# A change to a kernel

A Trainium2 kernel in raw Bass. Each change is traced through the code before it is run; then its result is given, and at the end why.

## The inputs

From the reference program:

~~~python
D_MODEL = 1024
BATCH = 1
SEQ = 512
DEPTH = 2
DEC_BATCH = 1
DEC_SEQ = 32
PAST_LEN = 512
CHUNK = 64
N_MIXERS = 2
N_GLA = (DEPTH + 1) // 2
N_DIFF = DEPTH // 2
GLA_HEADS = 4
GLA_DK = D_MODEL // 2 // GLA_HEADS
GLA_DV = D_MODEL // GLA_HEADS
GLA_RANK = 16
GLA_TAU = 16.0
GLA_IN = 2 * GLA_HEADS * GLA_DK + 2 * GLA_HEADS * GLA_DV + GLA_RANK
DIFF_HEADS = D_MODEL // 128
DIFF_HD = 64
DIFF_DV = 2 * DIFF_HD
DIFF_IN = DIFF_HEADS * (4 * DIFF_HD + DIFF_DV)
Q_BLOCK = 128
D_FF = 2816
CONV_W = 3
EPS = 1e-6
kernel_name = 'hybrid_gla_diffattn_convffn_stream_step'
~~~

The reference program's inputs, by name, type and shape:

~~~text
x_prompt: float32 [1, 512, 1024]
x_sample: float32 [1, 32, 1024]
state_gla: float32 [1, 1, 4, 128, 256]
cache_diff_k: float32 [1, 1, 512, 8, 2, 64]
cache_diff_v: float32 [1, 1, 512, 8, 128]
state_ffn_conv: float32 [2, 1, 2, 5632]
c_prompt: float32 [1, 1024]
c_sample: float32 [1, 1024]
norm_mix: float32 [2, 1024]
norm_ffn: float32 [2, 1024]
w_ada: float32 [2, 1024, 6144]
b_ada: float32 [2, 6144]
gla_w_in: float32 [1, 1024, 3088]
gla_w_alpha: float32 [1, 16, 512]
gla_b_alpha: float32 [1, 512]
gla_norm: float32 [1, 256]
gla_w_out: float32 [1, 1024, 1024]
diff_w_in: float32 [1, 1024, 3072]
diff_q_norm: float32 [1, 64]
diff_k_norm: float32 [1, 64]
diff_lambda: float32 [1, 4, 64]
diff_norm: float32 [1, 128]
diff_w_out: float32 [1, 1024, 1024]
ffn_w_in: float32 [2, 1024, 5632]
ffn_conv_w: float32 [2, 3, 5632]
ffn_conv_b: float32 [2, 5632]
ffn_w_out: float32 [2, 2816, 1024]
~~~

## The kernel

This version passes the check below. Parts that the changes do not touch are left out, as marked.

~~~python
import math
from contextlib import ExitStack
import concourse.bass as bass
from concourse import mybir
F32 = mybir.dt.float32
F32R = mybir.dt.float32r
BF16 = mybir.dt.bfloat16
U32 = mybir.dt.uint32
ALU = mybir.AluOpType
ACT = mybir.ActivationFunctionType
AX_X = mybir.AxisListType.X
P = 128
# ... lines 13 to 15 left out
BC = 256
D = 1024
KT = D // P
# ... lines 19 to 43 left out
FFN_ORDER = [("up", 0), ("up", 1), ("down", 0), ("up", 2), ("down", 1), ("up", 3), ("down", 2), ("down", 3)]
NADA = 6 * D // BC
LNEXP = "natural_log_exp_and_others"
ADA_ORDER = [(0, b) for b in range(8)] + [(0, b) for b in range(8, NADA)] + [(1, b) for b in range(NADA)]
GLA_RIDERS, FFN_RIDERS, LAST_RIDERS = list(range(8, 20)), list(range(20, 44)), list(range(44, 48))
# ... lines 49 to 51 left out
DC = D + 1
# ... lines 53 to 57 left out
for _name, _k in [("c", 2 * KT), ("norm_g", 4 * KT), ("b_ada", DEPTH * 6 * KT), ("gla_g", 2), ("d_gain", 1), ("q_gain", 1), ("k_gain", 1),
                  ("conv", 6 * DEPTH * 2 * FT)]:
    VEC[_name] = (_n, _k)
# ... lines 61 to 65 left out
for _name, _k in [("ident", P), ("sel", 2), ("cmask", P), ("bones", P), ("selm", 2 * TS), ("fold", TS), ("smask", TS), ("isc0", 1), ("isc1", 1)]:
    CST[_name] = (_n, _k)
# ... lines 68 to 70 left out
def ffn_blocks(l):
    out = []
    for kind, c in FFN_ORDER:
        out += [(kind, l, c, b) for b in range(CH[c] if kind == "up" else D // BC)]
    return out
def stream_blocks():
    out = [("qk", 0), ("v", 0), ("qk", 1), ("v", 1), ("r", 0), ("qk", 2), ("v", 2), ("r", 1), ("qk", 3), ("v", 3), ("r", 2), ("r", 3)]
    out += [("gout", b) for b in range(4)] + ffn_blocks(0)
    for p in range(NPAIR):
        out += [("dk", p), ("dq", p), ("dv", p)]
    return out + [("doutA", b) for b in range(4)] + [("doutB", 0)] + ffn_blocks(1)
BL = stream_blocks()
BN = {name: n for n, name in enumerate(BL)}
NB = len(BL)
ROW_KINDS = ("v", "dv")
ROW_BLOCKS = [n for n, name in enumerate(BL) if name[0] in ROW_KINDS]
RAW_FREED = {i: BN[("dk", 0)] if BL[n] == ("dv", 0) else ROW_BLOCKS[i - 1] for i, n in enumerate(ROW_BLOCKS) if i}
# ... lines 88 to 96 stand in the diff
PAIR_BANKS = [0, 1, 2, 3, 7, 6, 0, 1]
block_kt = lambda n: CH[BL[n][2]] if BL[n][0] == "down" else KA if BL[n][0] == "doutA" else KT
UNITS = []
for _b, _name in enumerate(BL):
    if _name[0] in ROW_KINDS:
# ... lines 102 to 110 stand in the diff
def unit_at(name, t, half):
    return BU[BN[name]][2 * t + half]
def place_units():
    bank, prev = [], []
    last, counts, small = {}, {True: 0, False: 0}, 0
    for u, (n, t, half) in enumerate(UNITS):
        kind = BL[n][0]
        if BL[n] in PAIRED:
            at = u - FIRST_U[BN[next(a for a, z in PAIRS if BL[n] in (a, z))]]
            b = at % 4 if kind in ("gout", "down") else PAIR_BANKS[at]
        elif kind == "up" and BL[n][2:] == (0, 2):
            b = (4, 5, 7, 6)[u - FIRST_U[n]]
        elif BL[n] in KMAJOR:
            b = u - FIRST_U[n]
# ... lines 125 to 130 stand in the diff
        prev.append(last.get(b))
        last[b] = u
    evac_no = [0] * len(UNITS)
    for n, name in enumerate(BL):
        if name[0] == "up" and name in PAIRED:
# ... lines 136 to 142 stand in the diff
        for u in us:
            on_act = BL[UNITS[u][0]][0] in ACT_KINDS
            counts[on_act] += 1
            evac_no[u] = counts[on_act]
# ... lines 147 to 159 stand in the diff
            low_prev.append(low_prev[n - 1])
        else:
            if n in ON_THIRD:
                hi.append((2, 0))
# ... lines 164 to 168 left out
            low.append((ring, 0))
            low_prev.append(low_last.get(ring))
            ring = (ring + 1) % 3
        hi_last[hi[n][0]] = n
        low_last[low[n][0]] = n
# ... lines 174 to 187 stand in the diff
    n = first + sum(len(pieces[w]) for w in pieces if w < which)
    return n + 1 + next(i for i, p in enumerate(pieces[which]) if p in ((m, half), (m, None)))
sq_at = lambda which, m, half: piece_count(KT, NORM_PIECES, which, m, half)
acc_at = lambda which, m, half: piece_count(KT // 2, ACC_PIECES, which, m, half)
sums_at = lambda which, half: 2 * which + half
# ... lines 193 to 198 stand in the diff
    return 6 + i % 2, 0, 6 + i % 2, BC
RIDER_AT = [rider_place(i) for i in range(NPRO)]
GLA_FILL = [
# ... lines 202 to 218 left out
DOUT_B = list(range(FIRST_U[BN[("doutB", 0)]], LAST_U[BN[("doutB", 0)]] + 1))
TAIL_A = 4
def diff_fill(p):
    us = block_units(("dv", p))[2:]
    if p + 1 < NPAIR:
        us = us + block_units(("dk", p + 1)) + block_units(("dq", p + 1)) + block_units(("dv", p + 1))[:2]
        steps = DIFF_STEPS
    else:
        us = us + DOUT_A[:-TAIL_A]
# ... lines 228 to 230 left out
class Steps:
    def __init__(self, eng, sem):
        self.eng, self.sem, self.n = eng, sem, 0
    def then(self, ins):
        self.n += 1
        ins.then_inc(self.sem, 1)
        self.eng.wait_ge(self.sem, self.n)
def hybrid_stream_step(nc, A, O):
    ctx = ExitStack()
    with ctx:
        def sb(name, shape, dt=F32, c=ctx):
            return c.enter_context(nc.sbuf_tensor(name, shape, dt))
        def sem(name):
            return ctx.enter_context(nc.semaphore(name))
# ... lines 245 to 345 left out
        pr = a_raw[:, :, 0:D].rearrange("p s (c n) -> p s c n", c=2)
# ... lines 347 to 349 left out
        def low_cols(t, n, c0, c1):
            slot, at = LOW_AT[n]
# ... lines 352 to 356 left out
        c_gla = [a_part[:, :, :].rearrange("p a b -> p (a b)"), sq_flat[:, 0:D]]
        prod_gla = oT[:, KT - 2:KT, :].rearrange("p k t -> p (k t)")[:, 0:D]
# ... lines 359 to 363 left out
        first_half, second_half = slice(0, KT * BC // 2), slice(KT * BC // 2, KT * BC)
        score_bank = lambda gu: 2 + 2 * (gu % 2)
        vec_in, cst_in, conv_in, masks_in = sem("vec_in"), sem("cst_in"), sem("conv_in"), sem("masks_in")
# ... lines 367 to 373 stand in the diff
        aw_in, gla_in, lam_loaded = sem("aw_in"), sem("gla_in"), sem("lam_loaded")
        s_in = [sem("s_in%d" % i) for i in range(2)]
        kc_in = [sem("kc_in%d" % i) for i in range(2)]
        out_done = sem("out_done")
        s_stored = [sem("s_stored%d" % i) for i in range(2)]
        k_stored = [sem("k_stored%d" % i) for i in range(2)]
        v_stored = [sem("v_stored%d" % i) for i in range(2)]
        nc_stored = sem("nc_stored")
        w_hi_ok, w_lo_ok = sem("w_hi_ok"), sem("w_lo_ok")
        unit_done, evac_a, evac_d = sem("unit_done"), sem("evac_a"), sem("evac_d")
        const_ok, smp_ok, warm_ok = sem("const_ok"), sem("smp_ok"), sem("warm_ok")
        c_zero, c_ok = sem("c_zero"), sem("c_ok")
        ada_mm_ok, ada_part_ok, ada_sel_ok, ada_ok = sem("ada_mm_ok"), sem("ada_part_ok"), sem("ada_sel_ok"), sem("ada_ok")
        sq_ok, acc_ok, sums_ok, rstd_ok = sem("sq_ok"), sem("acc_ok"), sem("sums_ok"), sem("rstd_ok")
        xs_ok, h_hi_ok, h_ok = sem("xs_ok"), sem("h_hi_ok"), sem("h_ok")
        dve_step, act_step = sem("dve_step"), sem("act_step")
        aw_hi_ok, aw_ok, alow_ok, al_one, alT_ok, att_zero = (sem(x) for x in ("aw_hi_ok", "aw_ok", "alow_ok", "al_one", "alT_ok", "att_zero"))
        logit_ok, lsp_ok, logit_out, b_ok, exp_ok, qkd_ok = (sem(x) for x in (
            "logit_ok", "lsp_ok", "logit_out", "b_ok", "exp_ok", "qkd_ok"))
        kd_turned, kd_out, att_ok, att_out = (sem(x) for x in ("kd_turned", "kd_out", "att_ok", "att_out"))
        u_ok, s_ok, o_ok, o_out, o_root, on_ok, on_turned, gated = (sem(x) for x in (
            "u_ok", "s_ok", "o_ok", "o_out", "o_root", "on_ok", "on_turned", "gated"))
        up_ok, conv_ok, silu_ok, prod_ok, act_hi_ok, act_ok = (sem(x) for x in (
            "up_ok", "conv_ok", "silu_ok", "prod_ok", "act_hi_ok", "act_ok"))
        lam_ok, lam_exp, lam_done = sem("lam_ok"), sem("lam_exp"), sem("lam_done")
        hsum_ok, hlog_ok, hinv_ok, heads_ok = (sem(x) for x in ("hsum_ok", "hlog_ok", "hinv_ok", "heads_ok"))
        sc_ok, mx_ok, p_ok, a_ok, a_turned, a_out, av_ok, av_out = (sem(x) for x in (
            "sc_ok", "mx_ok", "p_ok", "a_ok", "a_turned", "a_out", "av_ok", "av_out"))
        ort_ok, od_ok, od_turned, od_hi_ok, od_out = (sem(x) for x in ("ort_ok", "od_ok", "od_turned", "od_hi_ok", "od_out"))
# ... lines 403 to 405 left out
        def _(sp):
            def load(n):
                if n >= NB:
                    return
                if LOW_PREV[n] is not None:
                    sp.wait_ge(unit_done, LAST_U[LOW_PREV[n]] + 1)
                m = block_kt(n) * BC
                sp.dma_start(low_cols(w_raw, n, 0, m), A["wst"][n, :, 0:m]).then_inc(w_in[loaded_at(n)[0]], 16)
# ... lines 414 to 441 left out
            sp.dma_start(w_raw[:, 0, second_half], A["wst"][0, :, second_half]).then_inc(w_in[0], 16)
# ... lines 443 to 454 left out
            for n in range(3, NB):
                load(n)
                raw_load(n)
                done = BL[n - 3]
# ... lines 459 to 463 left out
                if done == ("gout", 0):
# ... lines 465 to 467 left out
                if done == ("down", 0, 2, 0) or done == ("down", 1, 2, 0):
# ... lines 469 to 471 left out
                if done == ("down", 0, 3, 3):
# ... lines 473 to 475 left out
            for m in range(KT):
                sp.wait_ge(evac_d, U_EVAC[FIRST_U[BN[("down", 1, 3, m // 2)]] + 2 * (m % 2) + 1])
# ... lines 478 to 485 left out
        def _(pool):
            pool.memset(ones[:, :], 1.0).then_inc(const_ok, 1)
            pool.memset(eps[:, :], EPS).then_inc(const_ok, 1)
            def row_load(n):
                for t in range(2):
                    if n:
                        pool.wait_ge(arow_ok, 4 * (n - 1) + 2 * (t + 1))
                    if n < len(GLA_RIDERS):
                        pool.dma_start(a_raw[:, t, 0:D], A["ada_g"][n, t]).then_inc(a_in[t], 16)
# ... lines 495 to 514 left out
            def values_out(p):
                pool.wait_ge(evac_d, U_EVAC[LAST_U[BN[("dv", p)]]])
# ... lines 517 to 537 left out
            pool.dma_start(c_row[:, :, 0:D], A["c_row"].partition_broadcast(P)).then_inc(crow_in, 16)
            pool.memset(c_row[:, :, D:DC], 1.0).then_inc(crow_one, 1)
# ... lines 540 to 542 left out
            pool.wait_ge(unit_done, LAST_U[BN[("down", 0, 3, 3)]] + 1)
# ... lines 544 to 556 left out
            pool.dma_start(c_row[:, :, 0:D], A["c_row"].partition_broadcast(P)).then_inc(crow_in, 16)
            pool.memset(c_row[:, :, D:DC], 1.0).then_inc(crow_one, 1)
# ... lines 559 to 561 left out
        def _(pe):
# ... lines 563 to 567 left out
            def unit_terms(u, k):
                n, t, half = UNITS[u]
                kind = BL[n][0]
# ... lines 571 to 579 left out
                if kind == "down":
                    s = slice(0, HALF) if half == 0 else slice(HALF, W)
                    x_hi, x_lo = act_hi[:, BL[n][2] % 2, k, s], act_lo[:, BL[n][2] % 2, k, s]
                elif kind == "doutA":
# ... lines 584 to 589 left out
            def bank_free(u):
                if U_PREV[u] is not None:
                    pe.wait_ge(*freed(U_PREV[u]))
            def sample_rows(u):
                n = UNITS[u][0]
                x = h_smp if BL[n][0] == "v" else h_smp2
                pe.wait_ge(smp_ok, 1 if BL[n][0] == "v" else 2)
                pe.wait_ge(v_raw_in, 16 * (ROW_BLOCKS.index(n) + 1))
# ... lines 598 to 602 left out
            def unit(u):
                n = UNITS[u][0]
                if u == FIRST_U[n]:
                    pe.wait_ge(w_lo_ok, n + 1)
                bank_free(u)
                if BL[n][0] in ROW_KINDS and UNITS[u][1] == NPR:
                    sample_rows(u)
                    return
                kt = block_kt(n) if BL[n][0] != "doutB" else KT - KA
# ... lines 612 to 619 left out
            def units(us):
                for u in us:
                    unit(u)
            def first_block(name, stage, ks=range(KT)):
                n = BN[name]
# ... lines 625 to 631 left out
                elif n == 0 and ks[0] == KT // 2:
# ... lines 633 to 668 left out
            def first_pair(which, name):
                us = pair_units(name)
                stage = (0, 2, 3, 4)[which]
                for half in range(2):
                    if half == 0:
                        pe.wait_ge(w_lo_ok, BN[name] + 1)
# ... lines 675 to 684 left out
                    if half == 0:
                        units(us[2:4])
                    elif which == 2:
# ... lines 688 to 690 left out
                    else:
                        units(us[6:8])
            def first_tile(k, turned=None, piece=None):
# ... lines 694 to 700 left out
                elif k == KT // 2:
# ... lines 702 to 705 left out
                if turned is not None:
# ... lines 707 to 713 left out
                elif k == KT // 2:
# ... lines 715 to 718 left out
                if piece is not None:
# ... lines 720 to 777 left out
            def state_terms(h, pair):
                s = h % 2
                if pair == 0:
                    pe.wait_ge(kd_out, h + 1)
                    pe.wait_ge(*freed(LAST_U[BN[("v", h)]]))
# ... lines 783 to 814 left out
            def gla_slot(h):
                s = h % 2
                todo = iter(fill_units(h))
                def fill(step):
                    units([next(todo) for _ in range(GLA_STEPS[h][step])])
# ... lines 820 to 855 left out
            units(v0[1:])
# ... lines 857 to 859 left out
            first_block(("gout", 0), 1, range(0, 4))
            turn_outputs(GH - 1, (4, 5, 6))
            first_block(("gout", 0), 1, range(4, 8))
            units(block_units(("gout", 1)))
            us = pair_units(("gout", 2))
            units(us[0:5])
            stats(1, 0)
            units(us[5:8])
            def ffn(l):
                for kind, c in FFN_ORDER:
                    if kind == "down":
                        pe.wait_ge(act_ok, l * FT + C0[c] + CH[c])
                    for b in range(CH[c] if kind == "up" else D // BC):
# ... lines 873 to 884 stand in the diff
                if p >= NPAIR:
                    return
                n, which, piece = 6 * p + idx, idx // 3, idx % 3
                src = (sq, sqq)[which]
                us = block_units((("dk", "dq")[which], p))
# ... lines 890 to 904 left out
            def turn_heads(p, part, bank):
# ... lines 906 to 908 left out
                elif bank == 7:
# ... lines 910 to 916 left out
            def scores(gu):
# ... lines 918 to 925 left out
                pe.wait_ge(heads_ok, 6 * p + 3 + (3 if j is None else j + 1))
                if j is None:
# ... lines 928 to 944 left out
            def turn_weights(gu):
# ... lines 946 to 954 left out
                if j is None:
# ... lines 956 to 965 left out
            def values(gu):
                p, i = divmod(gu, NU)
                j, r = UNIT_ORDER[i]
                s = p % 2
                b6 = value_bank(gu)
                pe.wait_ge(a_out, gu + 1)
                if b6 == 7:
                    pe.wait_ge(av_out, gu)
                    pe.wait_ge(hlog_ok, min(6 * p + (11 if i == NU - 3 else 12), 6 * NPAIR))
                    if p:
                        pe.wait_ge(od_out, 3 * p)
                if j in (None, 0):
                    pe.wait_ge(*freed(block_units(("dv", p))[r]))
                if j is None:
                    for b in range(NPAST + 1):
                        for jj in range(2):
                            e = slice(jj * EV, (jj + 1) * EV)
                            v = vc[:, s, b, e] if b < NPAST else vd[:, s, NPR, e]
                            ins = mm(ps[jj * TS:(jj + 1) * TS, 6, 0:EV], aT[:, gu % 2, b * 2 * TS + jj * TS:b * 2 * TS + (jj + 1) * TS], v,
                                     start=(b == 0), stop=(b == NPAST), skip_group_check=True)
                    for jj in range(2):
                        ins = mm(ps[jj * TS:(jj + 1) * TS, 6, EV:2 * EV], fold, vd[:, s, NPR, jj * EV:(jj + 1) * EV], start=True, stop=True,
                                 skip_group_check=True)
                else:
                    for b in range(r + 1):
                        ins = mm(ps[:, b6, 0:EV], aT[:, gu % 2, b * P:(b + 1) * P], vd[:, s, b, j * EV:(j + 1) * EV], start=(b == 0), stop=(b == r))
                ins.then_inc(av_ok, 1)
            first_pair(2, ("dk", 0))
# ... lines 994 to 1003 left out
            for p in range(NPAIR):
                last = p == NPAIR - 1
                todo = diff_fill(p)
                for i in range(NU):
# ... lines 1008 to 1016 left out
                    units(todo[i][-1:])
# ... lines 1018 to 1021 left out
                    values(gu)
            units(DOUT_A[-TAIL_A:-TAIL_A + 2])
# ... lines 1024 to 1026 left out
            units(DOUT_A[-TAIL_A + 2:])
            units(DOUT_B[0:KT + 3])
            stats(3, 0)
            units(DOUT_B[KT + 3:])
            ffn(1)
        @block.scalar
        def _(act):
            step = Steps(act, act_step)
            A_ = act.activation
            def split(n, part=None):
                if n >= NB:
                    return
                if HI_PREV[n] is not None:
                    act.wait_ge(unit_done, LAST_U[HI_PREV[n]] + 1)
                slot, count = loaded_at(n)
                act.wait_ge(w_in[slot], count)
                m = block_kt(n) * BC
                c0, c1 = (0, m) if part is None else (part * m // 2, (part + 1) * m // 2)
                ins = act.copy(hi_cols(n, c0, c1), low_cols(w_raw, n, c0, c1))
                if part != 0:
                    ins.then_inc(w_hi_ok, 1)
            def square(which, m, half=None):
                c = PIECE_COLS[half]
                if which:
                    act.wait_ge(evac_d, U_EVAC[square_unit(which, m, 1 if half is None else half)])
                    if m >= 2:
                        act.wait_ge(acc_ok, acc_at(which, max(1, m - 2), half))
                    else:
                        act.wait_ge(h_ok, (0, H_BASE[2], H_BASE[3], H_BASE[4])[which])
                else:
                    act.wait_ge(x_in[m // 2], 16)
                A_(sq[:, m % 2, c] if which else x_squares[m], xT[:, m, c], ACT.Square).then_inc(sq_ok, 1)
# ... lines 1059 to 1065 stand in the diff
                act.wait_ge(sums_ok, which + 1)
                hv = acc[:, :].rearrange("p (a t) -> p a t", a=2)
                step.then(A_(hv, ps[:, 4:6, 0:HALF], ACT.Ln, bias=eps[:, :], scale=1.0 / D))
                A_(acc[:, :], acc[:, :], ACT.Exp, scale=-0.5).then_inc(rstd_ok, 1)
            def half_root(which, half):
                act.wait_ge(sums_ok, sums_at(which, half))
                c = PIECE_COLS[half]
                step.then(A_(acc[:, c], ps[:, 4 + half, 0:HALF], ACT.Ln, bias=eps[:, :], scale=1.0 / D))
                A_(acc[:, c], acc[:, c], ACT.Exp, scale=-0.5).then_inc(rstd_ok, 1)
            def half_modulated(which, half, ks):
                l, sub = which // 2, which % 2
                for k in ks:
                    act.wait_ge(xs_ok, XS_BASE[which] + KT * half + k + 1)
                    for grp, c in ((0, slice(0, HALF)),) if half == 0 else ((0, slice(HALF, TP)), (1, slice(TP, T))):
                        ins = A_(h_hi[:, k, c], sq[:, k % 2, c], ACT.Identity, bias=ada[:, l, 3 * sub * KT + k, grp:grp + 1])
                    ins.then_inc(h_hi_ok, 1)
# ... lines 1082 to 1095 left out
            def evacuate(u, then_split=True):
                n, t, half = UNITS[u]
                kind = BL[n][0]
                if kind not in ACT_KINDS:
                    if u == LAST_U[n] and then_split:
                        split(n + 2)
# ... lines 1102 to 1105 left out
                if kind == "qk":
                    A_(qk[:, BL[n][1] % 2, t, s], ps[:, b, 0:HALF], ACT.Identity, scale=DK ** -0.5 if t == 0 else 1.0).then_inc(evac_a, 1)
                elif kind == "r":
                    if t == 0 and half == 0 and BL[n][1] >= 2:
                        act.wait_ge(gated, BL[n][1] - 1)
                    A_(rT[:, BL[n][1] % 2, t, s], ps[:, b, 0:HALF], ACT.Silu).then_inc(evac_a, 1)
                elif kind in ("dk", "dq"):
                    p = BL[n][1]
                    squares, dst, gain_ = (sq, kT, k_gain) if kind == "dk" else (sqq, qT, st[:, 0:1])
                    if t == 0 and half == 0 and p:
                        act.wait_ge(heads_ok, 6 * p - (3 if kind == "dk" else 0))
                        if p >= 2:
                            act.wait_ge(sc_ok, NU * (p - 1))
                            if kind == "dk":
# ... lines 1120 to 1122 left out
                if u == LAST_U[n] and then_split:
                    split(n + 2)
# ... lines 1125 to 1131 left out
            ready_root()
            for k in range(KT):
                square(0, k)
# ... lines 1135 to 1148 left out
            act.wait_ge(w_in[0], 16)
# ... lines 1150 to 1156 left out
            act.wait_ge(w_in[1], 16)
# ... lines 1158 to 1189 left out
            def gla_slot(h):
# ... lines 1191 to 1209 left out
                if last:
                    act.wait_ge(gated, GH - 1)
                    act.wait_ge(unit_done, LAST_U[BN[("r", GH - 1)]] + 1)
# ... lines 1213 to 1239 left out
            split(2)
# ... lines 1241 to 1248 left out
            output_hi(oT, 4)
            output_hi(oT, 5)
            split(BN[("gout", 1)])
# ... lines 1252 to 1302 stand in the diff
                act.copy(up[:, t, 2:2 + HALF], ps[:, U_BANK[u], 0:HALF]).then_inc(evac_a, 1)
            def ffn(l):
                tile = l * 2 * FT
                gates_done = l * FT
                ub = 0
                act.wait_ge(conv_in, 16)
                act.wait_ge(crow_in, 48 + 16 * l)
                A_(c_row[:, :, 0:D], c_row[:, :, 0:D], ACT.Silu).then_inc(crow_ok, 1)
# ... lines 1311 to 1317 stand in the diff
                        continue
                    if c >= 2:
                        act.wait_ge(unit_done, LAST_U[BN[("down", l, c - 2, 3)]] + 1)
                    for b in range(CH[c]):
                        n = BN[(kind, l, c, b)]
                        j = b % 2
                        for t in range(2):
# ... lines 1325 to 1327 left out
                            if BL[n] not in PAIR_OF:
                                head_in(u0, t, l, tile)
                            elif t == 0:
# ... lines 1331 to 1343 left out
                            if t == (0 if BL[n] in PAIR_OF else 1):
                                split(n + 2)
# ... lines 1346 to 1365 left out
            def exps(gu):
# ... lines 1367 to 1374 left out
                if j is None:
# ... lines 1376 to 1384 left out
            def values_out(gu):
# ... lines 1386 to 1393 left out
                if j is None:
# ... lines 1395 to 1421 left out
            us, dv0 = pair_units(("dk", 0)), block_units(("dv", 0))
# ... lines 1423 to 1434 left out
            for p in range(NPAIR):
                last = p == NPAIR - 1
                todo = diff_fill(p)
                for i in range(NU):
# ... lines 1439 to 1447 left out
                    for u in todo[i][-1:]:
                        evacuate(u, last and i < NU - 1)
                        if not last and u == LAST_U[UNITS[u][0]]:
                            owed = UNITS[u][0] + 2
                    if last and i == NU - 2:
                        split(BN[("doutB", 0)])
# ... lines 1454 to 1458 left out
                    if owed is not None:
                        split(owed)
# ... lines 1461 to 1464 left out
            split(BN[("up", 1, 0, 0)])
            for m in range(KT):
                square(3, m, 0)
            for m in range(3):
                square(3, m, 1)
            half_root(3, 0)
            half_modulated(3, 0, (0,))
            square(3, 3, 1)
            half_modulated(3, 0, (1,))
            square(3, 4, 1)
            square(3, 5, 1)
            half_modulated(3, 0, (2,))
            square(3, 6, 1)
            square(3, 7, 1)
            half_modulated(3, 0, (3,))
            split(BN[("up", 1, 0, 1)], 0)
            half_modulated(3, 0, (4, 5))
            split(BN[("up", 1, 0, 1)], 1)
            half_modulated(3, 0, range(6, KT))
            half_root(3, 1)
            half_modulated(3, 1, range(KT))
            ffn(1)
        @block.vector
        def _(dve):
            step = Steps(dve, dve_step)
            TT, STT = dve.tensor_tensor, dve.scalar_tensor_tensor
            def low(n, part=None):
                if n >= NB:
                    return
                m = block_kt(n) * BC
                dve.wait_ge(w_hi_ok, n + 1)
                if n:
                    dve.wait_ge(w_lo_ok, n)
                c0, c1 = (0, m) if part is None else (part * m // 2, (part + 1) * m // 2)
                ins = TT(low_cols(w_lo, n, c0, c1), low_cols(w_raw, n, c0, c1), f32(hi_cols(n, c0, c1)), ALU.subtract)
                if part != 0:
                    ins.then_inc(w_lo_ok, 1)
# ... lines 1502 to 1508 left out
            def ada_rows(end=GLA_ROWS_DONE):
# ... lines 1510 to 1525 left out
                x = a_raw[:, t, 0:D] if gla else a_raw[:, t, :]
# ... lines 1527 to 1534 left out
            def make_gain(which, ks, n_ada):
                l, sub = which // 2, which % 2
                dve.wait_ge(ada_ok, min(n_ada, NPRO))
                if which:
                    dve.wait_ge(arow_ok, FFN_ROWS_DONE if which >= 2 else GLA_ROWS_DONE)
                if which == 1:
                    dve.wait_ge(bias_ok, 1)
                k0, k1 = ks
                first = (3 * sub + 1) * KT
                step.then(STT(out=gain[:, k0:k1, :], in0=ada[:, l, first + k0:first + k1, :], scalar=1.0,
                              in1=norm_g[:, 2 * sub + l, k0:k1, None].broadcast_to([P, k1 - k0, 2]), op0=ALU.add, op1=ALU.mult))
# ... lines 1546 to 1564 left out
            def half_tiles(which, half, ks):
                l, sub = which // 2, which % 2
                for k in ks:
                    if k == 0:
                        dve.wait_ge(rstd_ok, sums_at(which, half))
                        half_scaled(which, half, 0)
                    if k + 1 < KT:
                        half_scaled(which, half, k + 1)
                    dve.wait_ge(h_hi_ok, NORM_H[which] + KT * half + k + 1)
                    for grp, c in ((0, slice(0, HALF)),) if half == 0 else ((0, slice(HALF, TP)), (1, slice(TP, T))):
# ... lines 1575 to 1615 stand in the diff
            def evacuate(u, then_low=True):
                n, t, half = UNITS[u]
                kind = BL[n][0]
                if kind == "doutA":
                    b = BL[n][1]
                    stream_unit(u, 2 * b + t, half, 6 + 2, 0, unit_at(("down", 0, 3, b), t, half))
                if kind in ("v", "dv"):
                    dve.wait_ge(unit_done, u + 1)
                    dst = v_r if kind == "v" else vd
                    if kind == "dv" and t == 0 and BL[n][1] >= 2:
                        p = BL[n][1]
                        dve.wait_ge(v_stored[p % 2], 48 * (p // 2))
                        dve.wait_ge(av_ok, NU * (p - 1))
                    if kind == "v" and t == 0 and BL[n][1] >= 2:
                        dve.wait_ge(o_ok, NR * (BL[n][1] - 1))
                    dve.tensor_copy(dst[:, BL[n][1] % 2, t, :], ps[:, U_BANK[u], 0:BC]).then_inc(evac_d, 1)
                if u == LAST_U[n] and then_low:
                    low(n + 2)
# ... lines 1634 to 1636 left out
            def stream_unit(u, m, half, gate_row, junk_cols, u_before):
                l = gate_row // 6
                if u_before is not None:
                    dve.wait_ge(evac_d, U_EVAC[u_before])
                dve.wait_ge(unit_done, u + 1)
                src = ps[:, U_BANK[u], :]
                pieces = [(0, 0, HALF, 0)] if half == 0 else [(0, HALF, TP, 0), (1, TP, T, PB + junk_cols)]
                for grp, c0, c1, at in pieces:
                    ins = STT(out=xT[:, m, c0:c1], in0=src[:, at:at + c1 - c0], scalar=ada[:, l, (gate_row % 6) * KT + m, grp:grp + 1],
                              in1=xT[:, m, c0:c1], op0=ALU.mult, op1=ALU.add)
                ins.then_inc(evac_d, 1)
            def stream_out(name, gate_row, junk_cols, before, rows=False):
                for u in block_units(name):
                    n, t, half = UNITS[u]
                    m = 2 * name[-1] + t
                    u_before = None
                    if before == ("doutB",):
                        u_before = DOUT_B[KT * half + m]
                    elif before is not None:
                        u_before = unit_at(before + (name[-1],), t, half)
# ... lines 1657 to 1666 stand in the diff
            dve.memset(c_st[:, :, :], 0.0).then_inc(c_zero, 1)
            dve.wait_ge(vec_in, 16)
            for i in range(4):
                dve.wait_ge(sq_ok, 2 * i + 2)
                TT(x_squares[2 * i], x_squares[2 * i], x_squares[2 * i + 1], ALU.add).then_inc(acc_ok, 1)
            rms = (acc[:, 0:TP], acc[:, TP:T])
            def gain_of(i):
                ada_add(i)
                make_gain(0, (i, i + 1), i + 1)
# ... lines 1676 to 1718 left out
            def decayed(h):
# ... lines 1720 to 1723 left out
                dve.wait_ge(evac_a, U_EVAC[LAST_U[BN[("qk", h)]]])
# ... lines 1725 to 1765 left out
            def gated_out(h, banks):
                dve.wait_ge(on_turned, h + 1)
                dve.wait_ge(evac_a, U_EVAC[LAST_U[BN[("r", h)]]])
# ... lines 1769 to 1815 left out
            low(2)
# ... lines 1817 to 1824 left out
            low(BN[("gout", 1)], 0)
            output_lo(oT, 1, 6)
            output_lo(oT, 1, 7)
# ... lines 1828 to 1834 stand in the diff
                gates_done = l * FT
                ub = 0
                def rows(k):
# ... lines 1838 to 1840 left out
                for t in range(2):
                    dve.memset(up[:, t, 0:2], 0.0).then_inc(conv_ok, 1)
                for kind, c in FFN_ORDER:
# ... lines 1844 to 1853 stand in the diff
                        n = BN[(kind, l, c, b)]
                        j = b % 2
                        for t in range(2):
# ... lines 1857 to 1863 left out
                            if t == (0 if BL[n] in PAIR_OF else 1):
                                low(n + 2)
# ... lines 1866 to 1899 left out
            def maxima(gu):
# ... lines 1901 to 1908 left out
                if j is None:
# ... lines 1910 to 1916 left out
            def combined(gu):
# ... lines 1918 to 1923 left out
                if j is None:
# ... lines 1925 to 1936 left out
            def weights_out(gu):
# ... lines 1938 to 1942 left out
                if j is None:
# ... lines 1944 to 1962 left out
            us, dv0 = pair_units(("dk", 0)), block_units(("dv", 0))
# ... lines 1964 to 1977 left out
            for p in range(NPAIR):
                last = p == NPAIR - 1
                todo = diff_fill(p)
                for i in range(NU):
# ... lines 1982 to 1989 left out
                    for u in todo[i][:-1]:
                        evacuate(u, False)
                        owed = UNITS[u][0] + 2 if u == LAST_U[UNITS[u][0]] else owed
# ... lines 1993 to 1998 left out
                    if last and i == NU - 1:
                        low(BN[("doutB", 0)])
                    elif owed is not None:
                        low(owed)
                        owed = None
                    for u in todo[i][-1:]:
                        evacuate(u, False)
                        owed = UNITS[u][0] + 2 if u == LAST_U[UNITS[u][0]] else owed
# ... lines 2007 to 2016 left out
            low(BN[("up", 1, 0, 0)])
            evacuate(DOUT_A[-TAIL_A + 3], False)
            def last_out(us):
                for u in us:
                    n, m, half = UNITS[u]
                    stream_unit(u, m, half, 6 + 2, 0, DOUT_A[2 * m + half])
            last_out(DOUT_B[0:KT])
            make_gain(3, (0, KT), 44)
            last_out(DOUT_B[KT:KT + 4])
            half_tiles(3, 0, (0,))
            last_out(DOUT_B[KT + 4:KT + 6])
            half_tiles(3, 0, (1,))
            last_out(DOUT_B[KT + 6:])
            half_tiles(3, 0, range(2, KT))
            low(BN[("up", 1, 0, 1)])
            half_tiles(3, 1, range(KT))
            ffn(1)
def _layout(inputs):
# ... lines 2035 to 2044 left out
    for n, name in enumerate(BL):
# ... lines 2046 to 2048 left out
        elif kind == "v":
            w = gw[:, 2 * NQ + i * DV:2 * NQ + (i + 1) * DV]
        elif kind == "r":
            w = gw[:, 2 * NQ + NV + i * DV:2 * NQ + NV + (i + 1) * DV]
        elif kind == "gout":
            w = go[:, i * BC:(i + 1) * BC]
        elif kind == "doutA":
            w = do[0:KA * P, i * BC:(i + 1) * BC]
        elif kind == "doutB":
            w = np.concatenate([do[(KA + k) * P:(KA + k + 1) * P, b * BC:(b + 1) * BC] for k in range(KT - KA) for b in range(4)], axis=0)
        elif kind in ("dq", "dk", "dv"):
            c0 = ("dq", "dk", "dv").index(kind) * D + i * BC
            w = dw[:, c0:c0 + BC]
        elif kind == "up":
# ... lines 2063 to 2073 left out
    A["ada_p"] = np.ascontiguousarray(f("w_ada")[0, :, 0:2 * D].reshape(KT, P, 2, KT, P).transpose(3, 1, 0, 2, 4).reshape(NPRO, P, KT * BC))
    A["c_row"] = np.concatenate([f("c_prompt"), f("c_sample")], axis=0)
    rows = np.zeros((len(FFN_RIDERS + LAST_RIDERS), 2, P, DC), np.float32)
    for n, i in enumerate(FFN_RIDERS + LAST_RIDERS):
        l, b = ADA_ORDER[i]
        for t in range(2):
            e = slice(b * BC + t * P, b * BC + (t + 1) * P)
            rows[n, t, :, 0:D] = f("w_ada")[l][:, e].T
            rows[n, t, :, D] = f("b_ada")[l, e]
    A["ada_r"] = rows
    A["ada_g"] = np.stack([f("w_ada")[0][:, i * BC:(i + 1) * BC].T.reshape(2, P, D) for i in GLA_RIDERS])
# ... lines 2085 to 2123 left out
def kernel(**inputs):
# ... lines 2125 to 2140 left out
    y = out[0].transpose(2, 1, 0).reshape(T, D)
# ... lines 2142 to 2146 left out
~~~

## The check

Each version is built for the chip and then run in the instruction-level simulator with its race detector on. The run must end, and the outputs must be finite and agree with the reference within bounds. A version can fail by a data race, a semaphore race, a deadlock, NaN or inf, wrong values, a read of memory that it has not written, or a refusal by the build. The simulator fills memory that was never written with NaN and refuses most reads of bytes that still belong to an earlier tile.

## Change 1, to the kernel above

~~~diff
--- before.py
+++ after.py
@@ -88,9 +88,9 @@
 RAW_AFTER = {max(n, RAW_FREED[i] + 3) if i else 2: i for i, n in enumerate(ROW_BLOCKS)}
 ACT_KINDS = ("qk", "r", "up", "dq", "dk")
 KA = 2 * (NPAIR - 1)
-BEFORE_NORM = [("gout",), ("down", 0, 3)]
 KMAJOR = [("qk", 0), ("gout", 0)]
-PAIRS = [(("gout", 2), ("gout", 3)), (("down", 0, 3, 2), ("down", 0, 3, 3)), (("dk", 0), ("dq", 0))]
+QUAD = [("down", 0, 3, b) for b in range(4)]
+PAIRS = [(("gout", 2), ("gout", 3)), (("dk", 0), ("dq", 0))]
 PAIRS += [(("up", l, 0, 0), ("up", l, 0, 1)) for l in range(DEPTH)]
 PAIR_OF = {a: b for a, b in PAIRS}
 PAIRED = [x for pair in PAIRS for x in pair]
@@ -102,9 +102,11 @@
         UNITS += [(_b, r, None) for r in range(NR)]
     elif _name[0] == "doutB":
         UNITS += [(_b, m, half) for half in range(2) for m in range(KT)]
+    elif _name == QUAD[0]:
+        UNITS += [(n, t, half) for half in range(2) for n in range(_b, _b + 4) for t in range(2)]
     elif _name in PAIR_OF:
         UNITS += [(n, t, half) for half in range(2) for n in (_b, _b + 1) for t in range(2)]
-    elif _name not in PAIR_OF.values():
+    elif _name not in PAIR_OF.values() and _name not in QUAD:
         UNITS += [(_b, t, half) for t in range(2) for half in range(2)]
 BU = [sorted((u for u in range(len(UNITS)) if UNITS[u][0] == n), key=lambda u: (UNITS[u][1], UNITS[u][2] or 0)) for n in range(NB)]
 FIRST_U, LAST_U = [min(us) for us in BU], [max(us) for us in BU]
@@ -125,6 +127,8 @@
         elif kind in ("qk", "v", "r", "dq", "dk", "dv", "doutA"):
             b = small % 2
             small += 1
+        elif BL[n] in QUAD:
+            b = (u - FIRST_U[BN[QUAD[0]]]) % 4
         else:
             b = (u - FIRST_U[n]) % 4
         bank.append(b)
@@ -136,7 +140,9 @@
             us = BU[n] if name not in PAIR_OF else [BU[n][i] for i in (0, 2, 1, 3)]
         elif name in PAIR_OF:
             us = range(FIRST_U[n], FIRST_U[n] + 8)
-        elif name in PAIRED:
+        elif name == QUAD[0]:
+            us = range(FIRST_U[n], FIRST_U[n] + 16)
+        elif name in PAIRED or name in QUAD:
             us = []
         else:
             us = range(FIRST_U[n], LAST_U[n] + 1)
@@ -147,13 +153,13 @@
     return bank, prev, evac_no
 U_BANK, U_PREV, U_EVAC = place_units()
 head_bank = lambda p, idx: 6 if (p == 0 and idx in (1, 3)) or (p and idx == 5) else 7
-SHARED = BN[("down", 0, 3, 3)]
+SHARED = (BN[QUAD[1]], BN[QUAD[3]])
 ON_THIRD = {BN[("up", 0, 0, 0)]: BN[("v", GH - 1)], BN[("dk", 0)]: BN[("up", 0, 0, 0)], BN[("doutB", 0)]: BN[("dv", NPAIR - 1)]}
 def place_weights():
     hi, hi_prev, low, low_prev = [], [], [], []
     hi_last, low_last, side, ring = {}, {}, 0, 0
     for n in range(NB):
-        if n == SHARED:
+        if n in SHARED:
             hi.append((hi[n - 1][0], CH[3] * BC))
             hi_prev.append(hi_prev[n - 1])
             low.append((low[n - 1][0], CH[3] * BC))
@@ -174,14 +180,14 @@
     return hi, hi_prev, low, low_prev
 HI_AT, HI_PREV, LOW_AT, LOW_PREV = place_weights()
 def loaded_at(n):
-    if n == SHARED:
-        return 3, 16
-    return LOW_AT[n][0], 16 * sum(LOW_AT[i][0] == LOW_AT[n][0] for i in range(n + 1) if i != SHARED)
+    if n in SHARED:
+        return 3 + SHARED.index(n), 16
+    return LOW_AT[n][0], 16 * sum(LOW_AT[i][0] == LOW_AT[n][0] for i in range(n + 1) if i not in SHARED)
 H_BASE = (0, KT, 2 * KT, 4 * KT, 6 * KT)
 NORM_H = (0, 2 * KT, 4 * KT, 6 * KT)
 XS_BASE = (0, KT, 3 * KT, 5 * KT)
-NORM_PIECES = {w: [(m, None) for m in range(4)] + [(m, half) for half in range(2) for m in range(4, KT)] for w in (1, 2)}
-NORM_PIECES[3] = [(m, half) for half in range(2) for m in range(KT)]
+NORM_PIECES = {1: [(m, None) for m in range(4)] + [(m, half) for half in range(2) for m in range(4, KT)]}
+NORM_PIECES.update({w: [(m, half) for half in range(2) for m in range(KT)] for w in (2, 3)})
 ACC_PIECES = {w: [p for p in NORM_PIECES[w] if 1 <= p[0] < KT - 1] for w in NORM_PIECES}
 PIECE_COLS = {None: slice(0, T), 0: slice(0, HALF), 1: slice(HALF, T)}
 def piece_count(first, pieces, which, m, half):
@@ -193,6 +199,7 @@
 on_act = lambda u: BL[UNITS[u][0]][0] in ACT_KINDS
 block_units = lambda name: BU[BN[name]]
 pair_units = lambda name: list(range(FIRST_U[BN[name]], FIRST_U[BN[name]] + 8))
+QUAD_UNITS = list(range(FIRST_U[BN[QUAD[0]]], FIRST_U[BN[QUAD[0]]] + 16))
 WARM_COLS = (512, 272, 512)
 WARM_TILE = 6
 def rider_place(i):
@@ -367,7 +374,7 @@
         first_in, first_hi_ok, first_low_ok, next_hi_ok = sem("first_in"), sem("first_hi_ok"), sem("first_low_ok"), sem("next_hi_ok")
         x_in = [sem("x_in%d" % i) for i in range(4)]
         pro_in = [sem("pro_in%d" % i) for i in range(8)]
-        w_in = [sem("w_in%d" % i) for i in range(4)]
+        w_in = [sem("w_in%d" % i) for i in range(5)]
         v_raw_in = sem("v_raw_in")
         a_in = [sem("a_in%d" % i) for i in range(2)]
         crow_in, crow_one, crow_ok, arow_ok, bias_ok = (sem(x) for x in ("crow_in", "crow_one", "crow_ok", "arow_ok", "bias_ok"))
@@ -873,12 +880,11 @@
                         name = (kind, l, c, b)
                         if name in PAIR_OF and kind == "up":
                             first_pair(1 + 2 * l, name)
-                        elif name in PAIR_OF:
-                            us = pair_units(name)
-                            units(us[0:5])
+                        elif name == QUAD[0]:
+                            units(QUAD_UNITS[0:10])
                             stats(2, 0)
-                            units(us[5:8])
-                        elif name not in PAIRED:
+                            units(QUAD_UNITS[10:16])
+                        elif name not in PAIRED and name not in QUAD:
                             units(block_units(name))
             ffn(0)
             def head_sums(p, idx):
@@ -1059,7 +1065,7 @@
             def square_unit(which, m, half):
                 if which == 3:
                     return DOUT_B[KT * half + m]
-                return unit_at({1: ("gout", m // 2), 2: ("down", 0, 3, m // 2)}[which], m % 2, half)
+                return unit_at({1: ("gout", m // 2), 2: QUAD[m // 2]}[which], m % 2, half)
             def ready_root():
                 act.preload_act_table_set(LNEXP)
             def root(which):
@@ -1252,51 +1258,63 @@
             act.wait_ge(gated, GH)
             output_hi(oT, 6)
             output_hi(oT, 7)
-            def squares_of(which, name):
-                n = BN[name + (0,)]
-                square(which, 0)
-                square(which, 1)
+            def squares_of_gout():
+                n = BN[("gout", 0)]
+                square(1, 0)
+                square(1, 1)
                 split(n + 2)
-                if which == 2:
-                    split(n + 3)
                 ready_root()
-                if which == 2:
-                    split(n + 4)
-                square(which, 2)
-                square(which, 3)
-                if which == 1:
-                    split(n + 3)
-                square(which, 4, 0)
-                if which == 1:
-                    split(n + 4)
-                square(which, 5, 0)
-                square(which, 6, 0)
-                square(which, 7, 0)
-                square(which, 4, 1)
-                half_root(which, 0)
-                if which == 1:
-                    half_modulated(which, 0, (0, 1, 2))
-                    square(which, 5, 1)
-                    half_modulated(which, 0, (3,))
-                    split(n + 5)
-                    half_modulated(which, 0, (4,))
-                    square(which, 6, 1)
-                    half_modulated(which, 0, (5, 6))
-                    square(which, 7, 1)
-                    half_modulated(which, 0, (7,))
-                else:
-                    half_modulated(which, 0, (0,))
-                    square(which, 5, 1)
-                    half_modulated(which, 0, (1, 2))
-                    square(which, 6, 1)
-                    split(n + 5, 0)
-                    half_modulated(which, 0, (3, 4))
-                    square(which, 7, 1)
-                    split(n + 5, 1)
-                    half_modulated(which, 0, range(5, KT))
-                half_root(which, 1)
-                half_modulated(which, 1, range(KT))
-            squares_of(1, ("gout",))
+                square(1, 2)
+                square(1, 3)
+                split(n + 3)
+                square(1, 4, 0)
+                split(n + 4)
+                square(1, 5, 0)
+                square(1, 6, 0)
+                square(1, 7, 0)
+                square(1, 4, 1)
+                half_root(1, 0)
+                half_modulated(1, 0, (0, 1, 2))
+                square(1, 5, 1)
+                half_modulated(1, 0, (3,))
+                split(n + 5)
+                half_modulated(1, 0, (4,))
+                square(1, 6, 1)
+                half_modulated(1, 0, (5, 6))
+                square(1, 7, 1)
+                half_modulated(1, 0, (7,))
+                half_root(1, 1)
+                half_modulated(1, 1, range(KT))
+            def squares_of_quad():
+                split(BN[QUAD[2]])
+                split(BN[QUAD[3]])
+                ready_root()
+                square(2, 0, 0)
+                square(2, 1, 0)
+                split(BN[("dk", 0)])
+                for m in range(2, KT):
+                    square(2, m, 0)
+                square(2, 0, 1)
+                half_root(2, 0)
+                square(2, 1, 1)
+                half_modulated(2, 0, (0,))
+                square(2, 2, 1)
+                half_modulated(2, 0, (1,))
+                square(2, 3, 1)
+                half_modulated(2, 0, (2,))
+                square(2, 4, 1)
+                half_modulated(2, 0, (3,))
+                square(2, 5, 1)
+                half_modulated(2, 0, (4,))
+                split(BN[("dq", 0)], 0)
+                square(2, 6, 1)
+                split(BN[("dq", 0)], 1)
+                half_modulated(2, 0, (5,))
+                square(2, 7, 1)
+                half_modulated(2, 0, (6, 7))
+                half_root(2, 1)
+                half_modulated(2, 1, range(KT))
+            squares_of_gout()
             def head_in(u, t, l, tile):
                 act.wait_ge(unit_done, u + 1)
                 act.wait_ge(conv_ok, 2 * l + 2 + max(l * 2 * FT, tile - 1))
@@ -1311,7 +1329,7 @@
                 for kind, c in FFN_ORDER:
                     if kind == "down":
                         if l == 0 and c == 3:
-                            squares_of(2, ("down", 0, 3))
+                            squares_of_quad()
                             continue
                         for b in range(D // BC):
                             split(BN[(kind, l, c, b)] + 2)
@@ -1575,41 +1593,56 @@
                         ins = STT(out=h_lo[:, k, c], in0=sq[:, k % 2, c], scalar=ada[:, l, 3 * sub * KT + k, grp:grp + 1], in1=f32(h_hi[:, k, c]),
                                   op0=ALU.add, op1=ALU.subtract)
                     ins.then_inc(h_ok, 1)
-            def stage_end(which, name, gate_row, junk_cols, before, n_ada):
+            def gout_end():
                 def out(u):
                     n, t, half = UNITS[u]
-                    b = BL[n][-1]
-                    stream_unit(u, 2 * b + t, half, gate_row, junk_cols, None if before is None else unit_at(before + (b,), t, half))
-                n = BN[name + (2,)]
-                us = pair_units(name + (2,))
+                    stream_unit(u, 2 * BL[n][-1] + t, half, 2, 0, None)
+                n = BN[("gout", 2)]
+                us = pair_units(("gout", 2))
                 for u in us[0:2]:
                     out(u)
-                if which == 1:
-                    low(n + 2)
+                low(n + 2)
                 for u in us[2:4]:
                     out(u)
-                make_gain(which, (0, KT), n_ada)
-                if which == 2:
-                    low(n + 2)
+                make_gain(1, (0, KT), 20)
                 out(us[4])
-                if which == 1:
-                    half_tiles(which, 0, (0, 1))
-                    out(us[5])
-                    half_tiles(which, 0, (2, 3))
-                    out(us[6])
-                    half_tiles(which, 0, (4, 5))
-                    out(us[7])
-                    half_tiles(which, 0, (6, 7))
-                    low(n + 3)
-                else:
-                    out(us[5])
-                    half_tiles(which, 0, (0, 1))
-                    out(us[6])
-                    half_tiles(which, 0, (2, 3))
-                    out(us[7])
-                    half_tiles(which, 0, range(4, KT))
-                    low(n + 3)
-                half_tiles(which, 1, range(KT))
+                half_tiles(1, 0, (0, 1))
+                out(us[5])
+                half_tiles(1, 0, (2, 3))
+                out(us[6])
+                half_tiles(1, 0, (4, 5))
+                out(us[7])
+                half_tiles(1, 0, (6, 7))
+                low(n + 3)
+                half_tiles(1, 1, range(KT))
+            def quad_end(before):
+                def out(us):
+                    for u in us:
+                        n, t, half = UNITS[u]
+                        b = BL[n][-1]
+                        stream_unit(u, 2 * b + t, half, 5, 2, unit_at(before + (b,), t, half))
+                us = QUAD_UNITS
+                low(BN[QUAD[2]])
+                out(us[0:2])
+                low(BN[QUAD[3]])
+                out(us[2:4])
+                low(BN[("dk", 0)])
+                out(us[4:8])
+                make_gain(2, (0, KT), 32)
+                out(us[8:11])
+                half_tiles(2, 0, (0,))
+                out(us[11:12])
+                half_tiles(2, 0, (1,))
+                out(us[12:13])
+                half_tiles(2, 0, (2,))
+                out(us[13:14])
+                half_tiles(2, 0, (3,))
+                out(us[14:15])
+                half_tiles(2, 0, (4,))
+                out(us[15:16])
+                half_tiles(2, 0, (5, 6, 7))
+                low(BN[("dq", 0)])
+                half_tiles(2, 1, range(KT))
             def output_lo(src, stage, k):
                 dve.wait_ge(h_hi_ok, H_BASE[stage] + k + 1)
                 TT(h_lo[:, k, :], src[:, k, :], f32(h_hi[:, k, :]), ALU.subtract).then_inc(h_ok, 1)
@@ -1657,10 +1690,7 @@
                     stream_unit(u, m, half, gate_row, junk_cols, u_before)
                     if rows and (t, half) != (1, 0):
                         ada_rows(FFN_ROWS_DONE)
-                if BN[name] != SHARED - 2:
-                    low(BN[name] + 2)
-                if BN[name] == SHARED - 3:
-                    low(SHARED)
+                low(BN[name] + 2)
             dve.wait_ge(const_ok, 2)
             for b in range(4):
                 dve.tensor_copy(h_lo[:, 0, b * P:(b + 1) * P], ones[:, :]).then_inc(warm_ok, 1)
@@ -1828,7 +1858,7 @@
             low(BN[("gout", 1)], 1)
             for b in range(2):
                 stream_out(("gout", b), 2, 0, None)
-            stage_end(1, ("gout",), 2, 0, None, 20)
+            gout_end()
             def ffn(l):
                 before = {0: ("gout",), 1: ("doutB",)}[l]
                 tile = l * 2 * FT
@@ -1844,10 +1874,11 @@
                     if kind == "down":
                         if c == 0:
                             dve.wait_ge(arow_ok, FIRST_GATES_DONE if l == 0 else ROWS_DONE)
-                        for b in range(2 if (l, c) == (0, 3) else D // BC):
-                            stream_out(("down", l, c, b), 6 * l + 5, 2, before, l == 0 and c < 3)
                         if (l, c) == (0, 3):
-                            stage_end(2, ("down", 0, 3), 5, 2, before, 32)
+                            quad_end(before)
+                        else:
+                            for b in range(D // BC):
+                                stream_out(("down", l, c, b), 6 * l + 5, 2, before, l == 0)
                         before = ("down", l, c)
                         continue
                     for b in range(CH[c]):
~~~

### Trace

1. Hunks in order.
- Tables: `BEFORE_NORM` goes, `QUAD` names the four ("down",0,3,b) blocks, and the down pair leaves `PAIRS`.
- `UNITS`: sixteen quad units, half-major.
- `place_units`: quad banks 0..3 by index mod 4, and evacuation numbers over sixteen units.
- `SHARED` becomes (Q1, Q3). `place_weights` and `loaded_at` follow, with semaphores `w_in[3]` and `w_in[4]`.
- `NORM_PIECES[2]` becomes all half pieces.
- `QUAD_UNITS` is added, and `w_in` has 5 entries.
- PE: ten quad units, `stats(2, 0)`, six units.
- ACT: `square_unit`, `squares_of_gout`, `squares_of_quad`.
- DVE: `gout_end`, `quad_end`, `stream_out` lows, and the ffn branch.

2. Unit numbers. With F = FIRST_U[Q0], half 0 is F..F+7 (Q0 t0, Q0 t1, Q1 t0 ... Q3 t1) and half 1 is F+8..F+15. LAST_U is F+9, F+11, F+13 and F+15 for Q0..Q3. `BU` sorts by (t, half), so `unit_at` index 2*t+half still fits. `UNITS` skips Q1..Q3 through `_name not in QUAD`, so nothing is listed twice. `evac_no` numbers F..F+15 in order at Q0 and `us = []` for the rest. `quad_end` emits us[0:2], [2:4], [4:8], [8:11], then 11..15 singly: the same order. The numbers match.

3. Do the weight slots collide? Let down(0,2,2) have high side a and down(0,2,3) side b. Then Q0 and Q1 take a, Q2 and Q3 take b, dk0 takes the third slot, dq0 takes a with previous user Q1 (`hi_last` is overwritten by the shared block), and dv0 takes b after Q3. The low ring, taking down(0,2,1) on 0: Q0/Q1 on 0 after down(0,2,1), Q2/Q3 on 1 after down(0,2,2), dk0 on 2 after down(0,2,3), dq0 on 0 after Q1, dv0 on 1 after Q3. Because LAST_U[Q1] = F+11 exceeds LAST_U[Q0] = F+9, waiting on Q1 frees both halves of the slot. The offset CH[3]*BC in a shared slot is the one the passing code already gave Q3, with the same block size.

4. Does `low` have a wait for the old low bytes? It has only `w_hi_ok`. For Q2, ACT's `split` has waited for LAST_U of down(0,2,3), later than down(0,2,2). For dk0 the high predecessor is old, so that wait alone would not cover slot 2; but ACT runs `split(BN[QUAD[2]])` earlier in its program, and that waited for down(0,2,3), slot 2's last user. dq0 waits F+12, which covers Q1. The raw copy is refilled after `sp.wait_ge(unit_done, LAST_U[LOW_PREV[n]] + 1)`, and PE had waited `w_lo_ok` before those units, so ACT and DVE had finished reading.

5. DMA semaphores. Q0 and Q1 load into the same ring slot back to back. Q1 signals `w_in[3]`, Q3 `w_in[4]`, each once to 16, and `loaded_at` leaves both out of the ring counts. The skill's DMA page warns that two transfers in flight on one semaphore can satisfy an early wait; separate semaphores avoid that here.

6. Who splits and lowers Q0 and Q1? ACT: `split(BN[(kind, l, c, b)] + 2)` at down(0,2,2) and (0,2,3). DVE: `low(BN[name] + 2)` at the same blocks. Then Q2, Q3, dk0 and dq0 follow in block order on both engines, as `w_hi_ok` and `w_lo_ok` counts require. The removed `SHARED - 3` case is replaced by `low(BN[QUAD[3]])`. No block is missed or doubled.

7. Deadlock, first half. PE F and F+1 need Q0; F+4 needs `low(Q2)`, DVE's first act; F+6 needs `low(Q3)`, after outs 0, 1. F+4 needs F evacuated, F+9 needs F+5. `low(dk0)` needs ACT's `split(dk0)`, after `square(2,0,0)` and `square(2,1,0)`, which need evacuations of F and F+1 only. Outs 4..7 follow, and ACT squares m 2..7. PE finishes F+9, then `stats(2, 0)` needs half 0 squares, all of whose units are out before `make_gain`. That call waits on row counts fed in part by streams with c < 3, as before, since quad blocks carried no rows earlier either.

8. Deadlock, second half. DVE outs 8, 9, 10: F+10 comes after the stats and its bank's F+6 is out. ACT does `square(2,0,1)` (F+8), then `half_root(2,0)`. DVE tile 0 needs modulated 0, behind `square(2,1,1)` (F+9). Tile 1 is behind `square(2,2,1)` (F+10), out. Tile 2 is behind F+11, out just before. Tile 3 is behind F+12, tile 4 behind F+13. Tile 5 is behind `split(dq0)` (F+11 on PE) and F+14, tiles 6 and 7 behind F+15, out before `half_tiles(2, 0, (5, 6, 7))`. Each need precedes its waiter. `low(dq0)` comes before `half_tiles(2, 1, ...)`, so the PE units of dq0 half 0 can run before the half 1 sums are consumed.

9. Could half squares race on `sq` or `acc`? Pieces are issued half 0 m 0..7, then half 1 m 0..7, equal to `NORM_PIECES[2]`. For m < 2 the wait is `h_ok` at H_BASE[3] = 32, the end of norm 1 on both halves. For m >= 2 it is `acc_at(2, max(1, m-2), half)`, so the slot m%2 has been summed. Half 1 columns are disjoint from those `half_scaled` writes for half 0. The summing code and `stats` are left out; `NORM_PIECES[3]` already has this shape, and `sq_at`/`acc_at` count generically.

10. PSUM. Quad units use banks 0..3 with `U_PREV` waits. The dk0/dq0 pair's first banks 0..3 follow F+12..F+15 through `last`. No bank is shared between engines at once.

11. Values. `quad_end` passes gate 5, junk 2, and `unit_at(("down",0,2,b), t, half)`; `before` is ("down",0,2) then. Row index 2*b+t is right. `gout_end` and `squares_of_gout` unfold to the old which == 1 branches with the same order, gate 2 and n_ada 20.

12. Forecast. No fault was found in the printed lines. What remains is hidden code that might assume an absolute ring slot or the old pieces. The riskiest new access is `low(BN[("dk", 0)])` into slot 2, closed by ACT's earlier `act.wait_ge(unit_done, LAST_U[HI_PREV[n]] + 1)` for Q2. The version is expected to pass.

Verdict before the run: it passes the check (chance of passing: 80 in 100).

### Result

The version passed the check. It also gave the right result on a Trainium2 chip.

## Why change 1 passed

A near version failed with a semaphore race:

~~~text
SemaphoreRace: SP (I-204) increments semaphore 123:w_in3 from 16 to 32 and is not ordered after Activation (I-13112)'s wait for it >= 16, which can be met by SP (I-200) (incremented it to 16) and also by this update: on hardware the wait may pass after either.
~~~

From that version to this one:

~~~diff
--- before.py
+++ after.py
@@ -182,5 +182,5 @@
 def loaded_at(n):
     if n in SHARED:
-        return 3, 16 * (SHARED.index(n) + 1)
+        return 3 + SHARED.index(n), 16
     return LOW_AT[n][0], 16 * sum(LOW_AT[i][0] == LOW_AT[n][0] for i in range(n + 1) if i not in SHARED)
 H_BASE = (0, KT, 2 * KT, 4 * KT, 6 * KT)
@@ -375,5 +375,5 @@
         x_in = [sem("x_in%d" % i) for i in range(4)]
         pro_in = [sem("pro_in%d" % i) for i in range(8)]
-        w_in = [sem("w_in%d" % i) for i in range(4)]
+        w_in = [sem("w_in%d" % i) for i in range(5)]
         v_raw_in = sem("v_raw_in")
         a_in = [sem("a_in%d" % i) for i in range(2)]
~~~

The risky place is the completion count for the two appended blocks. `SHARED` now holds two blocks, and `load` signals each one's DMA on `w_in[loaded_at(n)[0]]`. `return 3 + SHARED.index(n), 16`, with five `w_in` semaphores, gives `QUAD[1]` its own `w_in[3]` and `QUAD[3]` its own `w_in[4]`, each raised once to 16.

The near version returned `3, 16 * (SHARED.index(n) + 1)`, so both loads raised `w_in[3]` and ACT waited for 16, then 32. Its message reports SP (I-204) raising `w_in3` from 16 to 32, not ordered after Activation (I-13112)'s wait for 16. Likely I-200 is `QUAD[1]`'s load and I-204 `QUAD[3]`'s. In the printed `load`, the only wait before `QUAD[3]`'s DMA is `LOW_PREV`, copied from `QUAD[2]` and pointing to an earlier down block. Nothing printed there waits for ACT's split of `QUAD[1]` or for the completion of that block's load.

The rule is on the Trainium skill's DMA page, and the message shows a case of it: with two DMAs in flight on one semaphore, early engine completions of the second can fill the first's count, so where a wait takes the first's count alone, each in-flight slot needs its own semaphore. The kernel before had one shared block, so `w_in[3]` received a single load.

The trace in hindsight. The forecast was right. Step 5 decided it: one semaphore per appended block, with the DMA page's reason, which is what the near version's message shows.

Two details are false. Step 4 says of `low`: "It has only `w_hi_ok`". The printed `low` also has `dve.wait_ge(w_lo_ok, n)`, which waits for DVE's own previous `low`; it does not wait for PE's reads of the old low bytes, so the step's conclusion stands. Step 8: "Tile 2 is behind F+11, out just before". `out(us[11:12])` precedes `half_tiles(2, 0, (1,))`, and F+12 is the unit out just before tile 2; the order has one more unit of slack than stated, and the conclusion stands.

Steps 3 and 4 fill in left-out lines of `place_weights` (the high-side toggle). Step 9 relies on left-out summing and `stats` code. The pass settles those doubts for the simulator, and the reported chip run gave the right result.

To carry over. When a change gives a special-cased load a second instance, and each load is waited for by a count of its own, check that each DMA that can be in flight has its own semaphore, or that the second is issued only after the wait on the first or after the first has completed.
